# A change to a kernel

A Trainium2 kernel in Tile for eight cores. Each change is traced through the code before it is run; then its result is given, and at the end why.

## The inputs

From the reference program:

~~~python
D_MODEL = 1024
BATCH = 1
SEQ = 512
DEPTH = 2
GRID_W = 64
CTX_LEN = 256
D_MIX = D_MODEL
N_GROUPS_MIX = 4
GROUP_W = D_MIX // N_GROUPS_MIX
D_FF = 4 * D_MODEL
NORM_EPS = 1e-6
GN_EPS = 1e-5
CONV_K = 31
CONV_NORM_GROUPS = 4
RW_HEAD = 64
RW_HEADS = GROUP_W // RW_HEAD
RW_DECAY_LORA = 64
RW_A_LORA = 64
RW_GATE_LORA = 128
RW_LNX_EPS = 64e-5
POOL_WINDOWS = (2, 4, 8, 16)
POOL_CH = GROUP_W // len(POOL_WINDOWS)
MLA_HEADS = 4
MLA_NOPE = 64
MLA_ROPE = 32
MLA_V = 64
MLA_Q_RANK = 256
MLA_KV_RANK = 128
ROPE_BASE = 10000.0
Q_BLOCK = 128
N_CONV_IN = 2 * GROUP_W
N_POOL_IN = GROUP_W
N_Q_IN = MLA_Q_RANK
N_RW_IN = 3 * GROUP_W + RW_GATE_LORA + 2 * RW_DECAY_LORA + 2 * RW_A_LORA
N_KV_IN = MLA_KV_RANK + MLA_ROPE
OFF_POOL = N_CONV_IN
OFF_Q = OFF_POOL + N_POOL_IN
OFF_RW = OFF_Q + N_Q_IN
OFF_KV = OFF_RW + N_RW_IN
P_IN = OFF_KV + N_KV_IN
RW_R = 0
RW_K = GROUP_W
RW_V = 2 * GROUP_W
RW_G = 3 * GROUP_W
RW_W = RW_G + RW_GATE_LORA
RW_A = RW_W + 2 * RW_DECAY_LORA
~~~

The reference program's inputs, by name, type and shape, before any split over the cores:

~~~text
x: bfloat16 [1, 512, 1024]
c: bfloat16 [1, 1024]
ctx: bfloat16 [1, 256, 1024]
c_ctx: bfloat16 [1024]
ada_w: bfloat16 [2, 1024, 6144]
ada_b: bfloat16 [2, 6144]
norm1_g: bfloat16 [2, 1024]
norm2_g: bfloat16 [2, 1024]
w_in: bfloat16 [2, 1024, 2336]
w_out: bfloat16 [2, 1024, 1024]
conv_dw: bfloat16 [2, 31, 256]
conv_db: bfloat16 [2, 256]
conv_gn_g: bfloat16 [2, 256]
conv_gn_b: bfloat16 [2, 256]
conv_pw: bfloat16 [2, 256, 256]
pool_w: bfloat16 [2, 4, 64, 64]
pool_scale: bfloat16 [2, 256]
rw_mu_prev: bfloat16 [2, 1152]
rw_mu_next: bfloat16 [2, 1152]
rw_w0: bfloat16 [2, 2, 256]
rw_w2: bfloat16 [2, 2, 64, 256]
rw_a0: bfloat16 [2, 2, 256]
rw_a2: bfloat16 [2, 2, 64, 256]
rw_g2: bfloat16 [2, 128, 256]
rw_kk: bfloat16 [2, 256]
rw_ka: bfloat16 [2, 256]
rw_rk: bfloat16 [2, 4, 64]
rw_lnx_g: bfloat16 [2, 256]
rw_lnx_b: bfloat16 [2, 256]
mla_qn_g: bfloat16 [2, 256]
mla_wuq: bfloat16 [2, 256, 384]
mla_kvn_g: bfloat16 [2, 128]
mla_wukv: bfloat16 [2, 128, 512]
mlp_w1: bfloat16 [2, 1024, 4096]
mlp_w2: bfloat16 [2, 4096, 1024]
final_g: bfloat16 [1024]
~~~

## The kernel

This version passes the check below. Parts that the changes do not touch are left out, as marked.

~~~python
import contextlib
import numpy as np
import ml_dtypes
import concourse.bass as bass
from concourse import mybir
F = mybir.ActivationFunctionType
A = mybir.AluOpType
AX = mybir.AxisListType
BF = mybir.dt.bfloat16
F32 = mybir.dt.float32
G8 = [list(range(8))]
ALL8 = ("core_a", "core_b", "hbm")
HD = ("core_a", "core_b")
CDEC = 0.5 * float(np.exp(-0.5))
def input_shard_spec():
    return {
        "x": (None, ALL8, None),
        "ctx": (None, ALL8, None),
        "ada_w": (None, None, ALL8),
        "ada_b": (None, ALL8),
        "mlp_w1": (None, None, ALL8),
        "mlp_w2": (None, ALL8, None),
# ... lines 23 to 30 left out
def host_tables():
# ... lines 32 to 54 left out
        inv = np.zeros((128, 2, 96))
# ... lines 56 to 62 left out
        hp = (c // 2) % 2
        cf[c, 64 * hp:64 * hp + 64, 258] = 1.0
    return cb.astype(ml_dtypes.bfloat16), cf
def bc(ap, axis, n):
    a = ap.unsqueeze(axis)
    shp = list(a.shape)
    shp[axis] = n
    return a.broadcast_to(shp)
def kernel(tc, ins, outs):
    nc = tc.nc
    V, S, P, T, DQ = nc.vector, nc.scalar, nc.gpsimd, nc.tensor, nc.sync
# ... lines 74 to 79 left out
    QS = [slice(0, 64), slice(64, 128)]
    MAN = {mybir.EngineType.PE, mybir.EngineType.DVE, mybir.EngineType.Activation, mybir.EngineType.Pool}
    SYNC = mybir.DependencyInfo(mybir.DependencyClass.Sync, mybir.DependencyReason.DATA)
    hd64 = (pid // 2) * 64
    d64 = (pid % 2) * 64
    with tc.sbuf_pool(name="sb", bufs=1) as sb, tc.psum_pool(name="pA", bufs=4) as pA, \
            tc.psum_pool(name="pB", bufs=2) as pB, tc.psum_pool(name="pC", bufs=2) as pC:
        def st(name, shape, dt=BF, tag=None):
            return sb.tile(list(shape), dt, name=name, tag=tag or name)
        def pa(dt=F32):
            return pA.tile([128, 512 if dt == F32 else 1024], dt, tag="a", name="psa")
        def pb(dt=F32):
            return pB.tile([128, 512 if dt == F32 else 1024], dt, tag="b", name="psb")
        def pc(dt=F32):
            return pC.tile([128, 512 if dt == F32 else 1024], dt, tag="c", name="psc")
        def mm(out, lhsT, rhs, start=True, stop=True):
            return T.matmul(out, lhsT, rhs, start=start, stop=stop, skip_group_check=True)
        def tr(out, in_, ident):
            return T.transpose(out, in_, ident)
        def act(out, in_, f, **k):
            return S.activation(out, in_, f, **k)
        def tt(out, a, b, op, eng=None):
            return (eng or V).tensor_tensor(out=out, in0=a, in1=b, op=op)
        def ts(out, a, s1, s2, op0, op1=A.bypass, eng=None):
            return (eng or V).tensor_scalar(out, a, s1, s2, op0, op1)
        def stt(out, a, s, b, op0, op1):
            return V.scalar_tensor_tensor(out=out, in0=a, scalar=s, in1=b, op0=op0, op1=op1)
        def exchange(pairs):
            with tc.collective(replica_groups=G8, shared_outs=[o for o, _, _ in pairs], sems=1) as cc:
                (recv,) = cc.sems
                inc = 0
                for o, i, k in pairs:
                    inc += cc.remote_dma_broadcast_einops(o, i, remote_sem=recv, **k)
                cc.wait_inc(recv, inc, acquire=[o for o, _, _ in pairs])
        cin = st("cin", [16, 128])
        DQ.dma_start(out=cin[0:8, :], in_=ins["c"][0].rearrange("(k p) -> k p", p=128))
        S.dma_start(out=cin[8:16, :], in_=ins["c_ctx"][:].rearrange("(k p) -> k p", p=128))
        ident = st("ident", [128, 128])
        S.dma_start(out=ident[:], in_=id_d[:, :])
        r128 = lambda ap: ap.rearrange("l (k p) -> k l p", p=128)
        RA = st("prowA", [32, 2, 128])
# ... lines 121 to 124 left out
        S.dma_start(out=RA[16:22], in_=r128(ins["ada_b"]))
        S.dma_start(out=RA[0:8], in_=r128(ins["norm1_g"]))
        S.dma_start(out=RA[8:16], in_=r128(ins["norm2_g"]))
# ... lines 128 to 136 left out
        TRI = cb[:, 0:128]
# ... lines 138 to 141 left out
        I2 = cb[:, 448:512]
# ... lines 143 to 147 left out
        ones64 = st("ones64", [128, 64])
# ... lines 149 to 163 left out
        pb3 = st("pb3", [128, 3, 771])
# ... lines 165 to 186 left out
        SEG = ((0, 0, 64), (1, 64, 96))
        def load_params():
            R = st("prow", [85, 2, 128])
# ... lines 190 to 200 left out
            SW = {}
# ... lines 202 to 227 left out
        def load_poolw():
            for g in range(4):
                o = 64 * (g % 2)
                DQ.dma_start(out=SW["poolw"][o:o + 64, :, g // 2, o:o + 64], in_=ins["pool_w"][:, g].rearrange("l p c -> p l c"))
        def conv_diags(l, eng):
            cvd = st("cvd", [128, 62, 64])
            for j in range(0, 62, 16):
                n = min(16, 62 - j)
                tt(cvd[:, j:j + n, :], bc(I2, 1, n), bc(pars[:, l, j:j + n], 2, 64), A.mult, eng=eng)
            return cvd
        def load_in(l, dep=None):
            W = {}
            wi = ins["w_in"][l].rearrange("(k p) c -> p k c", p=128)
            W["rwg"] = st("w_rwg", [128, 8, 1152])
            for k in range(0, 8, 2):
                later(dep, W["rwg"][:, k:k + 2, :], wi[:, k:k + 2, 1024:2176])
            W["qkv"] = st("w_qkv", [128, 8, 416])
            later(dep, W["qkv"][:, :, 0:256], wi[:, :, 768:1024])
            later(dep, W["qkv"][:, :, 256:416], wi[:, :, 2176:2336])
            for nm in ("w2d", "a2d", "w0", "poolw"):
                W[nm] = SW[nm][:, l]
            return W
        def load_cp(l, W):
            wi = ins["w_in"][l].rearrange("(k p) c -> p k c", p=128)
            W["cp"] = st("w_cp", [128, 8, 768], tag="big2")
            for k in range(0, 8, 4):
                DQ.dma_start(out=W["cp"][:, k:k + 4, :], in_=wi[:, k:k + 4, 0:768])
        def later(dep, out, in_):
            d = DQ.dma_start(out=out, in_=in_)
            if dep is not None:
                tc.add_manual_dep(d.ins, dep.ins.name, SYNC, reason="weights behind the exchange")
        def load_mix(l, W, dep):
            W["wukv"] = st("wukv", [128, 512])
            later(dep, W["wukv"][:], ins["mla_wukv"][l])
            W["wuq"] = st("wuq", [128, 2, 384])
            later(dep, W["wuq"][:], ins["mla_wuq"][l].rearrange("(k p) c -> p k c", p=128))
            W["g2"] = st("g2", [128, 256])
            later(dep, W["g2"][:], ins["rw_g2"][l])
            W["pw"] = st("pw", [128, 2, 256])
            later(dep, W["pw"][:], ins["conv_pw"][l].rearrange("(k p) c -> p k c", p=128))
        def load_out(l, W, dep):
            W["out"] = st("w_out", [128, 8, 1024])
            wo = ins["w_out"][l].rearrange("(k p) c -> p k c", p=128)
            for k in range(0, 8, 2):
                later(dep, W["out"][:, k:k + 2, :], wo[:, k:k + 2, :])
        def load_mlp(l, W, dep):
            W["w1"] = st("w1", [128, 8, 512])
            w1 = ins["mlp_w1"][l].rearrange("(k p) c -> p k c", p=128)
            W["w2"] = st("w2", [128, 4, 1024])
            w2 = ins["mlp_w2"][l].rearrange("(k p) c -> p k c", p=128)
            for k in range(2):
                later(dep, W["w1"][:, 4 * k:4 * k + 4, :], w1[:, 4 * k:4 * k + 4, :])
            for k in range(2):
                later(dep, W["w2"][:, 2 * k:2 * k + 2, :], w2[:, 2 * k:2 * k + 2, :])
        def ada(l):
# ... lines 283 to 300 left out
            return m6, gm
        def rms_rep(n, pool=pa):
            sq = st("sq", [128, 8, 96])
            act(sq[:, :, 0:n], x[:, :, 0:n], F.Square)
            p = pool()
            for k in range(8):
                mm(p[0:n, 0:1], sq[:, k, 0:n], ones_c[:], start=(k == 0), stop=(k == 7))
            v = st("rv", [96, 1], F32)
            ts(v[0:n], p[0:n, 0:1], 1.0 / 1024, 1e-6, A.mult, A.add)
            r = st("rr", [96, 1], F32)
            tt(r[0:n], v[0:n], mhalf[0:n, 0:1], A.pow, eng=P)
            dg = st("dg", [96, 96], F32)
            ts(dg[0:n, 0:n], identf[0:n, 0:n], r[0:n], None, A.mult)
            p2 = pool()
            mm(p2[:, 0:n], ones_f[0:n, :], dg[0:n, 0:n])
            return p2
        def norm_mod(dst, pieces, gmi, m6, jb, n, done, lo=None):
# ... lines 318 to 322 left out
            R = rms_rep(n)
# ... lines 324 to 337 left out
        def resid(po, m0, nm, a0, pc, m6, jg):
            tmp = st("rtmp", [128, 8, 64], F32, tag="hid")
            for s, a, b in pc:
                t = tmp[:, 0:nm, 0:b - a]
                xs = x[:, m0:m0 + nm, a:b]
                tt(t, po[:, :, a - a0:b - a0], bc(m6[:, jg, m0:m0 + nm, s], 2, b - a), A.mult)
                last = tt(xs, xs, t, A.add)
            return last
        def layer(l, W, m6, gm, hooks):
            NT = 96 if l == 0 else 64
            HT = NT // 2
# ... lines 349 to 351 left out
            NB = 3 if l == 0 else 2
# ... lines 353 to 358 left out
            wwa = wr[:, :, 896:1152].rearrange("p k (a d c) -> p k d a c", a=2, d=2)
            def fm(ps, j, w):
                for k in range(8):
                    wk = w(k)
                    if len(wk.shape) == 2:
                        mm(ps[:, 96 * j:96 * j + 96], wk, h[:, k, :], start=(k == 0), stop=(k == 7))
                    else:
                        for a in range(2):
                            mm(ps[64 * a:64 * a + 64, 96 * j:96 * j + 96], wk[:, a], h[:, k, :], start=(k == 0), stop=(k == 7))
# ... lines 368 to 396 left out
            with (tc.issue_after(hooks["prev"].ins) if hooks["prev"] else contextlib.nullcontext()):
                dgs = []
                for g in range(3):
                    M = 128
# ... lines 401 to 420 left out
            def rope(dst, src, nh, n, tmpname, eng=V):
                t1 = st(tmpname + "a", [96, nh, 32], F32)
                t2 = st(tmpname + "b", [96, nh, 32], F32)
                tt(t1[0:n], src, bc(cosT[0:n], 1, nh), A.mult, eng=eng)
                for a in range(2):
                    for j in range(2):
                        o, q_ = 16 * a + 8 * j, 16 * a + 8 * (1 - j)
                        tt(t2[0:n, :, o:o + 8], src[:, :, q_:q_ + 8], bc(sinT[0:n, o:o + 8], 1, nh), A.mult, eng=eng)
                tt(dst, t1[0:n], t2[0:n], A.add, eng=eng)
            def stack(dst, src, lo_at, eng=V):
                hi = [j for j in range(3) if j != lo_at]
                for j in hi:
                    eng.tensor_copy(dst[:, :, j, :], src)
                tt(dst[:, :, lo_at, :], src, dst[:, :, hi[0], :], A.subtract, eng=eng)
            kv = {}
            def kv_thread():
# ... lines 437 to 447 left out
                QN = st("QN", [128, 3, 2, 96])
# ... lines 449 to 469 left out
            def own_thread():
                tcg = st("tcg", [128, 192], F32)
                act(tcg[:], p3_[:, 192:384], F.Tanh, scale=0.5)
                stt(own[:, 0:2, :].rearrange("p a t -> p (a t)"), tcg[:], 1.0, p3_[:, 0:192], A.add, A.mult)
                yield
                p4_ = pc()
                for a in range(2):
                    fm(p4_, a, lambda k: W["cp"][:, k, 512 + 128 * a:640 + 128 * a])
                fm(p4_, 2, lambda k: wr[:, k, 768:896])
                S.copy(own[:, 2:5, :].rearrange("p a t -> p (a t)"), p4_[:, 0:288])
                exchange([(Eall[:, 1:9], own[:], dict(repeat="R p f t -> S p R f t"))])
# ... lines 481 to 495 left out
            def local_thread():
                u5 = st("u5", [128, 5, 3, 62])
                def nslot(s, a):
                    return Eall[:, bass.ds(pid + s, 1), :, a:a + 15].rearrange("p o f t -> p (o f) t")
# ... lines 500 to 553 left out
                for a in range(2):
                    for j in range(31):
                        for q in QS:
                            mm(pcv[q, 96 * a:96 * a + NT], hooks["cvd"][q, 2 * j + a, :], uc[q, a, 0:NB, j:j + 32], start=(j == 0), stop=(j == 30))
                        if j % 6 == 5:
                            yield
# ... lines 560 to 562 left out
                for a in range(2):
                    tr(pt[0:NT, 128 * a:128 * a + 128], cv[:, a, 0:NT], ident[:])
                yield
                xh = groupnorm(pt[0:NT, 0:256], 1e-5, "cg_")
                yield
                pt2 = pc(BF)
                for a in range(2):
                    tr(pt2[:, 96 * a:96 * a + NT], xh[0:NT, 128 * a:128 * a + 128], ident[0:NT, 0:NT])
                gh = st("gh", [128, 4], F32)
                ts(gh[:], par[:, 64:68], 0.5, None, A.mult)
                yield
                zc = st("zc", [128, 2, 96], F32)
# ... lines 575 to 589 left out
            def att_thread():
# ... lines 591 to 595 left out
                for hh in range(4):
                    o = 64 * (hh % 2)
                    tr(pt[o:o + 64, 128 * (hh // 2):128 * (hh // 2) + 128], wkv4[:, hh, 0, :], ident[:])
                wukT = st("wukT", [128, 2, 128])
                S.copy(wukT[:].rearrange("p a c -> p (a c)"), pt[:, 0:256])
                def hilo(dst, ps):
                    f = st("hlf", [128, 2, 96], F32, tag="tcg")
                    S.copy(f[:, :, 0:NT], ps)
                    S.copy(dst[0], f[:, :, 0:NT])
                    tt(dst[1], f[:, :, 0:NT], dst[0], A.subtract, eng=P)
# ... lines 606 to 618 left out
                for e in range(2):
# ... lines 620 to 622 left out
                    q = slice(64 * e, 64 * e + 64)
                    for hp in range(2):
                        for a in range(2):
                            mm(pqa[:, 96 * hp:96 * hp + NT], wukT[q, hp, :], qn2[q, a, hp, 0:NT], start=(a == 0), stop=(a == 1))
                    qd = qab[:].rearrange("p a (hp e) t -> p a hp e t", e=2)
                    hilo((qd[:, 0, :, e, 0:NT], qd[:, 1, :, e, 0:NT]), pqa[:, 0:192].rearrange("p (a t) -> p a t", t=96)[:, :, 0:NT])
                yield
# ... lines 630 to 643 left out
                for hh in range(4):
                    tr(pt[0:96, 96 * hh:96 * hh + NT], qst[0:NT, hh].rearrange("p a c -> p (a c)"), ident[0:NT, 0:NT])
                qrT = st("qrT", [96, 4, 96])
                V.tensor_copy(qrT[:, :, 0:NT], pt[0:96, 0:384].rearrange("p (h t) -> p h t", t=96)[:, :, 0:NT])
                PT = st("PT", [96, 8, 384], tag="hid")
                NP = 384 if l == 0 else 256
                def score(dst, n_, hh, t0, t1, r0, r1, k0, k1):
                    a, b = ((qab[:, 0, hh, t0:t1], ckv[:, r0:r1, 0, k0:k1]), (qab[:, 1, hh, t0:t1], ckv[:, r0:r1, 0, k0:k1]),
                            (qab[:, 0, hh, t0:t1], ckv[:, r0:r1, 1, k0:k1]), (qrT[:, hh, t0:t1], krT[:, r0:r1, k0:k1]))[n_]
                    return mm(dst, a, b, start=(n_ == 0), stop=(n_ == 3))
                def softmax(parts, name, pr):
                    mx = st("mx" + name, [128, 3], F32)
                    sm = st("sm" + name, [128, 3], F32)
                    for i, (ps, d) in enumerate(parts):
                        V.tensor_reduce(mx[:, i:i + 1], ps, AX.X, A.max)
                    if len(parts) == 2:
                        tt(mx[:, 0:1], mx[:, 0:1], mx[:, 1:2], A.max)
                    ts(mx[:, 2:3], mx[:, 0:1], -sc, None, A.mult)
                    for i, (ps, d) in enumerate(parts):
                        act(d, ps.rearrange("p (r t) -> p r t", r=d.shape[1]), F.Exp, scale=sc, bias=mx[:, 2:3], accum_out=sm[:, i:i + 1])
                    if len(parts) == 2:
                        tt(sm[:, 0:1], sm[:, 0:1], sm[:, 1:2], A.add)
                    V.reciprocal(sm[:, 2:3], sm[:, 0:1])
                    return sm[:, 2:3]
                def flip(pr, o):
                    pt = pb(BF)
                    for r in range(8):
                        tr(pt[0:96, 128 * r:128 * r + 128], pr[:, r, :], ident[:])
                    V.tensor_copy(PT[:, :, o:o + 128], pt[0:96, :].rearrange("p (r t) -> p r t", r=8))
                yield
                inv = {}
                for hp in range(2):
                    s1, s2 = pb(), pb()
                    for s_, r_ in ((s1, 0), (s2, 4)):
                        for n_ in range(4):
                            for e in range(2):
                                first = score(s_[64 * e:64 * e + 64, 0:384], n_, 2 * hp + e, 0, 64, r_, r_ + 4, 0, 96)
                                if hp == e == r_ == n_ == 0:
                                    hooks["gathered"](first)
                            if n_ % 2:
                                yield
                    pr = sb.tile([128, 8, 96], BF, name="pr", tag="pr", bufs=2)
                    inv[hp] = softmax([(s1[:, 0:384], pr[:, 0:4, :]), (s2[:, 0:384], pr[:, 4:8, :])], f"l{hp}", pr)
                    yield
                    flip(pr, 128 * hp)
                    yield
                if l == 0:
                    s1 = pb()
                    for hh in range(4):
                        pass
                    for n_ in range(4):
                        for hh in range(4):
                            score(s1[32 * hh:32 * hh + 32, 0:256], n_, hh, 64, 96, 0, 8, 64, 96)
                    yield
                    prc = sb.tile([128, 8, 96], BF, name="pr", tag="pr", bufs=2)
                    P.memset(prc[:], 0.0)
                    inv[2] = softmax([(s1[:, 0:256], prc[:, :, 64:96])], "c", prc)
                    yield
                    flip(prc, 256)
                yield
                pol = pb()
                for r in range(8):
                    mm(pol[:, 0:NP], ckt[:, r, :], PT[:, r, 0:NP], start=(r == 0), stop=(r == 7))
                ol = st("ol", [128, 384])
                S.copy(ol[:, 0:NP], pol[:, 0:NP])
                yield
                yat = st("yat", [128, 2, 96])
                po = pb()
                for hp in range(2):
                    for e in range(2):
                        hh = 2 * hp + e
                        mm(po[64 * e:64 * e + 64, 64 * hp:64 * hp + 64], ol[:, 64 * hh:64 * hh + 64], wkv4[:, hh, 1, :])
                yield
                yt = st("yt", [128, 3, 64])
                for hp in range(2):
                    act(yt[:, hp, :], po[:, 64 * hp:64 * hp + 64], F.Copy, scale=inv[hp])
                if l == 0:
                    poc = pb()
                    for hh in range(4):
                        mm(poc[32 * hh:32 * hh + 32, 0:64], ol[:, 256 + 32 * hh:288 + 32 * hh], wkv4[:, hh, 1, :])
                    act(yt[:, 2, :], poc[:, 0:64], F.Copy, scale=inv[2])
                for hp in range(2):
                    pt = pb(BF)
                    for e in range(2):
                        q = slice(64 * e, 64 * e + 64)
                        tr(pt[q, 0:64], yt[q, hp, :], ident[q, q])
                    S.copy(yat[:, hp, 0:64], pt[:, 0:64])
                if l == 0:
                    pt = pb(BF)
                    tr(pt[0:64, 0:128], yt[:, 2, :], ident[:])
                    for hh in range(4):
                        S.copy(yat[64 * (hh % 2):64 * (hh % 2) + 64, hh // 2, 64:96], pt[0:64, 32 * hh:32 * hh + 32])
                yd["yat"] = yat
            def runs(r, g, o, n):
                if o + 128 * n <= 771:
                    return pb3[r, g, o:o + 128 * n].rearrange("q (i u) -> q i u", u=128)[:, :, 0:64]
                return pb3[r, g, o - 64:o - 64 + 128 * n].rearrange("q (i u) -> q i u", u=128)[:, :, 64:128]
            def shift2(g):
                z = [pa(), pa()]
                for i0, n, o in ((0, 2, 0), (2, 4, 257)):
                    for t in range(3):
                        for p in range(2):
                            for r in range(2):
                                mm(z[r][QS[p], 64 * i0:64 * i0 + 64 * n], dgs[g][QS[r], t, :], runs(QS[r], g, o + 64 * p + t, n), start=(t == 0), stop=(t == 2))
                return z
            lo = slice(64, 128)
            SVf = st("SVf", [128, 12, 64])
            SVb = st("SVb", [128, 12, 64])
            BV = st("BV", [128, 12, 64])
            v = lambda t: t[lo, 0:384].rearrange("p (i t) -> p i t", t=64)
            par2 = lambda t, p: t[lo].rearrange("v (i p) t -> v i p t", p=2)[:, :, p, :]
            v3 = lambda t: t[:].rearrange("p (i t) -> p i t", t=64)
            p3 = lambda t: t[:, 0:384].rearrange("p (i t) -> p i t", t=64)
            rkb = st("rkb", [128, 64])
            ts(rkb[:], hdc(3).broadcast_to([128, 64]), 1.0, None, A.mult)
            a0h = st("a0h", [128, 1], F32)
            ts(a0h[:], hdc(2), 0.5, None, A.mult)
            hka = st("hka", [128, 2], F32)
            ts(hka[:, 0:1], hdc(1), -1.0, 1.0, A.mult, A.add)
            def value_thread():
                for p in range(2):
                    pv_ = pc()
                    for i in range(6):
                        c = 2 * i + p
                        o = (0 if c < 4 else 1) + 64 * c
                        for t in range(3):
                            mm(pv_[lo, 64 * i:64 * i + 64], pb3[:, 2, o + t:o + t + 64], dgs[2][:, t, :], start=(t == 0), stop=(t == 2))
                    S.copy(par2(SVf, p), v(pv_))
                    yield
                P.tensor_copy(SVb[lo], SVf[lo])
                for p in range(2):
                    pk = pc()
                    for i in range(6):
                        mm(pk[lo, 64 * i:64 * i + 64], BK[QS[p], i, 1, :], Rt[QS[p], i, :])
                    tt(par2(base, p)[:, :, 0:64], v(pk), bc(mINC[lo], 1, 6), A.mult)
                    yield
                    pbn = pc()
                    for i in range(6):
                        mm(pbn[lo, 64 * i:64 * i + 64], rkd[QS[p], 64 * i:64 * i + 64], rkb[QS[p], :])
                    tt(par2(BV, p), v(pbn), par2(SVf, p), A.mult)
                    yield
                    pk = pc()
                    for i in range(6):
                        mm(pk[lo, 64 * i:64 * i + 64], BK[QS[p], i, 1, :], I2[QS[p], :])
                    S.copy(par2(base, p)[:, :, 64:128], v(pk))
                    P.tensor_copy(base[0:64].rearrange("v (i p) t -> v i p t", p=2)[:, :, p, 0:64], Rt[QS[p]])
                    yield
                for p in range(2):
                    pe = pc()
                    for i in range(6):
                        mm(pe[0:64, i:i + 1], lw[QS[p], i, :], ones_c[QS[p], :])
                    act(EC[:, :, p], pe[0:64, 0:6], F.Exp)
                ECv = EC[:].rearrange("v i p -> v (i p)")
                ts(ECf[:], ECv, dsel[0:64, 0:1], None, A.mult)
                ts(ECb[:], ECv, dsel[0:64, 1:2], None, A.mult)
                yield
                for c0 in (0, 6):
                    pbv = pc()
                    for c in range(c0, c0 + 6):
                        mm(pbv[0:64, 64 * (c - c0):64 * (c - c0) + 64], BV[lo, c, :], I2[lo, :])
                    S.copy(YB[:, 1, c0:c0 + 6, :].rearrange("p c t -> p (c t)"), pbv[0:64, 0:384])
                    yield
            EC = st("EC", [64, 6, 2], F32)
            ECf = st("ECf", [64, 12], F32)
            ECb = st("ECb", [64, 12], F32)
            YB = st("YB", [64, 2, 12, 64])
            threads = dict(kv=kv_thread(), own=own_thread(), loc=local_thread(), att=att_thread(), val=value_thread())
            def fill(nm, n=1):
                for _ in range(n):
                    if next(threads[nm], 0) == 0:
                        return
            def drain():
                for _ in range(64):
                    fill("att")
                    fill("loc")
            fill("kv", 2)
            fill("own")
            zw, za = shift2(0)
            fill("kv")
            th = st("th", [128, 384])
            act(th[:], zw[:, 0:384], F.Tanh)
# ... lines 825 to 828 left out
            S.copy(zks[:], zk[:, 0:384])
            fill("kv")
            pw_ = pa()
            mm(pw_[:, 0:384], ones_r[:], bc(W["w0"], 1, 6), start=True, stop=False)
            for i in range(6):
                for q in QS:
                    mm(pw_[q, 64 * i:64 * i + 64], th[q, 64 * i:64 * i + 64], W["w2d"][q], start=False, stop=True)
            pal = pa()
            for q in QS:
                mm(pal[q, 0:384], W["a2d"][q], zal[q, :])
            sg = st("sgw", [128, 384])
            act(sg[:], pw_[:, 0:384], F.Tanh, scale=0.5)
            kkr = st("kkr", [128, 384])
            ts(kkr[:], zks[:], hdc(0), None, A.mult)
            sqk = st("sqk", [128, 384])
            tt(sqk[:], kkr[:], kkr[:], A.mult)
            tha = st("tha", [128, 384])
            act(tha[:], pal[:, 0:384], F.Tanh, scale=0.5, bias=a0h[:])
            zrs = st("zrs", [128, 384], tag="Uo")
            S.copy(zrs[:], zr[:, 0:384])
            lw = st("lw", [128, 6, 64])
            ts(lw[:].rearrange("p i k -> p (i k)"), sg[:], -CDEC, -CDEC, A.mult, A.add)
            ssk = pa()
            for i in range(6):
                for q in QS:
                    mm(ssk[q, i:i + 1], sqk[q, 64 * i:64 * i + 64], ones_c[q, :])
            Eis = st("Eis", [128, 6, 128])
            Ein = st("Ein", [128, 6, 64])
            for hh in range(2):
                pl = pa()
                for i in range(3):
                    for q in QS:
                        mm(pl[q, 128 * i:128 * i + 128], lw[q, 3 * hh + i, :], TRI[q, :])
                plv = pl[:, 0:384].rearrange("p (i c) -> p i c", c=128)
                act(Ein[:, 3 * hh:3 * hh + 3, :], plv[:, :, 0:64], F.Exp, scale=-1.0)
                act(Eis[:, 3 * hh:3 * hh + 3, :], plv, F.Exp)
            fill("kv", 2)
            fill("own")
            av = st("av", [128, 384], tag="sgw")
            ts(av[:], tha[:], 0.5, 0.5, A.mult, A.add)
            uv = st("uv", [128, 384], tag="th")
            ts(uv[:], av[:], hdc(1), hka[:, 0:1], A.mult, A.add)
            kd = st("kd", [128, 384])
            tt(kd[:], zks[:], uv[:], A.mult)
            t1 = st("t1", [128, 384], tag="zal")
            tt(t1[:], kkr[:], av[:], A.mult)
            D2 = st("D2", [128, 6], F32)
            ts(D2[:], ssk[:, 0:6], 1e-24, None, A.max)
            V.reciprocal(D2[:], D2[:])
            dD = st("dD", [128, 6, 64])
            tt(dD[:], bc(I2, 1, 6), bc(D2[:], 2, 64), A.mult)
            pD = pa()
            for q in QS:
                mm(pD[q, 0:384], ones64[q, :], dD[q].rearrange("p i t -> p (i t)"))
            fill("att", 2)
            kkn = st("kkn", [128, 384])
            tt(kkn[:], kkr[:], pD[:, 0:384], A.mult)
            AR = st("AR", [128, 6, 2, 64])
            BK = st("BK", [128, 6, 2, 64])
            At = AR[:, :, 0, :]
            Rt = AR[:, :, 1, :]
            rkd = st("rkd", [128, 384])
            tt(rkd[:], zrs[:], kd[:], A.mult, eng=P)
            def mmp(f, lhsT, rhs, i0=0, n=6):
                ps = pa()
                w = rhs(0, QS[0]).shape[-1]
                for i in range(i0, i0 + n):
                    for q in QS:
                        mm(ps[q, w * (i - i0):w * (i - i0) + w], lhsT(i, q), rhs(i, q))
                return ps[:, 0:w * n].rearrange("p (i t) -> p i t", t=w)
            sel = lambda t: (lambda i, q: t[q, i, :])
            flat2 = lambda t: (lambda i, q: t[q, i].rearrange("p a t -> p (a t)"))
            Q = st("Q0", [128, 6, 64])
            U = st("U0", [128, 6, 64])
            Uo = st("Uo", [128, 6, 64])
            AA = st("AA", [128, 6, 128])
            Z = st("Z0", [128, 6, 128])
            M1 = st("M1", [128, 6, 64])
            pus, pvs = [], []
            for hh in range(2):
# ... lines 909 to 912 left out
                tt(Rt[:, sl], v3(zrs)[:, sl], Eis[:, sl, 0:64], A.mult)
                pvs.append(mmp(0, lambda i, q: AR[q, i, 0, :], flat2(BK), 3 * hh, 3))
                pus.append(mmp(0, lambda i, q: BK[q, i, 0, :], flat2(AR), 3 * hh, 3))
            zraw = st("zraw", [128, 6, 128], tag="Z1")
            for hh in range(2):
                sl = slice(3 * hh, 3 * hh + 3)
                tt(Q[:, sl, :], pvs[hh][:, :, 0:64], bc(mQA[:, 0:64], 1, 3), A.mult)
                tt(U[:, sl, :], pus[hh][:, :, 0:64], bc(mUR[:, 0:64], 1, 3), A.mult)
                S.copy(AA[:, sl, 64:128], pvs[hh][:, :, 64:128])
                S.copy(zraw[:, sl, :], pus[hh])
            fill("att", 1)
            tt(M1[:], Q[:], bc(I2, 1, 6), A.add)
            tt(Uo[:], zraw[:, :, 0:64], bc(mUo, 1, 6), A.mult, eng=P)
            tt(Z[:, :, 0:64], zraw[:, :, 64:128], bc(mINC, 1, 6), A.mult, eng=P)
            tt(AA[:, :, 64:128], AA[:, :, 64:128], bc(mQA[:, 64:128], 1, 6), A.mult, eng=P)
            def ev(name, ps, eng, add=None):
                t = st(name, [128, 6, 64], tag=dict(N1="U0", NT1="Q0", N2="U2", NT2="Q2", NT4="U4", M2="tha", M3="kkr").get(name, name))
                if add is not None:
                    tt(t[:], ps, add[:], A.add)
                elif eng is S:
                    S.copy(t[:], ps)
                else:
                    V.tensor_copy(t[:], ps)
                return t
            def zstep(lhsT, Zi, name, neg=False):
                Zn = st(name, [128, 6, 128], tag=dict(Z2="Z0").get(name, name))
                for hh in range(2):
                    sl = slice(3 * hh, 3 * hh + 3)
                    pz = mmp(0, sel(lhsT), sel(Zi), 3 * hh, 3)
                    if neg:
                        stt(Zn[:, sl, :], Zi[:, sl, :], -1.0, pz, A.mult, A.subtract)
                    else:
                        tt(Zn[:, sl, :], pz, Zi[:, sl, :], A.add)
                return Zn
            pu, pv = mmp(0, sel(Q), sel(U)), mmp(0, sel(U), sel(Q))
            fill("val")
            U2, Q2 = ev("U2", pu, S), ev("Q2", pv, V)
            pT = pc(BF)
            for i in range(6):
                for q in QS:
                    tr(pT[q, 64 * i:64 * i + 64], BK[q, i, 0, :], ident[q, q])
                    tr(pT[q, 384 + 64 * i:448 + 64 * i], AR[q, i, 0, :], ident[q, q])
            S.copy(Z[:, :, 64:128], pT[:, 0:384].rearrange("p (i t) -> p i t", t=64))
            S.copy(AA[:, :, 0:64], pT[:, 384:768].rearrange("p (i t) -> p i t", t=64))
            pu, pv = mmp(0, sel(Q2), sel(U2)), mmp(0, sel(U2), sel(M1))
            fill("val")
            U4, M2 = ev("U4", pu, S), ev("M2", pv, V, M1)
            M3 = ev("M3", mmp(0, sel(U4), sel(M2)), V, M2)
            fill("att")
            pn, pnt = mmp(0, sel(M3), sel(Uo)), mmp(0, sel(Uo), sel(M3))
            N, NT_ = ev("N1", pn, S), ev("NT1", pnt, V)
            Z1 = st("Z1", [128, 6, 128])
            for hh in range(2):
                pz = mmp(0, sel(M3), sel(Z), 3 * hh, 3)
                (S.copy if hh else V.tensor_copy)(Z1[:, 3 * hh:3 * hh + 3, :], pz)
            fill("val")
            fill("att")
            pn, pnt = mmp(0, sel(NT_), sel(N)), mmp(0, sel(N), sel(NT_))
            N2, NT2 = ev("N2", pn, S), ev("NT2", pnt, S)
            Z2 = zstep(NT_, Z1, "Z2")
            fill("val")
            fill("att")
            NT4 = ev("NT4", mmp(0, sel(N2), sel(NT2)), S)
            fill("val")
            fill("att")
            Z3 = zstep(NT2, Z2, "Z1")
            fill("val", 4)
            fill("att")
            Z = zstep(NT4, Z3, "Z2", neg=True)
            fill("val", 9)
            fill("att")
            Wt = st("Wt", [128, 12, 128])
            Wv = Wt[:].rearrange("q (g i p) t -> q g i p t", p=2, g=2)
            pwg = []
            for g in range(2):
                pws = [pc(), pc()] if g else [pa(), pa()]
                for ii in range(3):
                    for p in range(2):
                        mm(pws[p][:, 128 * ii:128 * ii + 128], ident[:], base[:, 6 * g + 2 * ii + p, :], start=(ii == 0), stop=False)
                pwg.append(pws)
            for g in range(2):
                pws = pwg[g]
                for ii in range(3):
                    for p in range(2):
                        mm(pws[p][:, 128 * ii:128 * ii + 128], AA[QS[p], 3 * g + ii, :], Z[QS[p], 3 * g + ii, :], start=False, stop=True)
                V.tensor_copy(Wv[:, g, :, 0, :], pws[0][:, 0:384].rearrange("q (i t) -> q i t", t=128))
                S.copy(Wv[:, g, :, 1, :], pws[1][:, 0:384].rearrange("q (i t) -> q i t", t=128))
# ... lines 1000 to 1002 left out
            ob = [3, 2, 1, 0] + list(range(11, 3, -1))
            pys = [pa(), pa()]
            begun = set()
            def y_part(c, lhsT, rhs):
                b = c // 6
                mm(pys[b][0:64, 64 * (c % 6):64 * (c % 6) + 64], lhsT, rhs, start=(b not in begun), stop=True)
                begun.add(b)
            for n in range(12):
                cf_, cb_ = of[n], ob[n]
                if n < 11:
                    pf, pbk = pa(), pa()
                    mm(pf[0:64, 0:64], Wt[:, cf_, 64:128], SVf[:, cf_, :])
                    ts(SVf[0:64, of[n + 1], :], pf[0:64, 0:64], ECf[:, cf_:cf_ + 1], None, A.mult)
                    mm(pbk[0:64, 0:64], Wt[:, cb_, 64:128], SVb[:, cb_, :])
                    act(SVb[0:64, ob[n + 1], :], pbk[0:64, 0:64], F.Copy, scale=ECb[:, cb_:cb_ + 1])
                y_part(cf_, SVf[:, cf_, :], Wt[:, cf_, 0:64])
                y_part(cb_, SVb[0:64, cb_, :], Wt[0:64, cb_, 0:64])
                if n < 11:
                    fill("loc" if n % 2 else "att", 1)
            S.copy(YB[:, 0, 0:6, :].rearrange("p c t -> p (c t)"), pys[0][0:64, 0:384])
            V.tensor_copy(YB[:, 0, 6:12, :].rearrange("p c t -> p (c t)"), pys[1][0:64, 0:384])
            YR = st("YR", [64, 8, 2, 96])
            prs = [(YR[:, :, a, 0:64], YB[:, a, 4:12, :], dict(rearrange="R v S t -> S v R t")) for a in range(2)]
            if l == 0:
                prs += [(YR[:, :, a, 64:96], YB[:, a, 0:4, :].rearrange("v c (u t) -> v (c u) t", t=32),
                         dict(rearrange="R v S t -> S v R t")) for a in range(2)]
            exchange(prs)
            drain()
            ycv, ypl, yat = yd["ycv"], yd["ypl"], yd["yat"]
            nm = 512 // NT if l else 4
            pos = []
            def out_part(po, m0, parts, first):
                for m in range(m0, m0 + nm):
                    for k, src in parts:
                        mm(po[:, NT * (m - m0):NT * (m - m0) + NT], W["out"][:, k, 128 * m:128 * m + 128], src[:, k % 2, 0:NT],
                           start=(first and m == m0 and k == 0), stop=(k == 3))
            for m0 in range(0, 8, nm):
                pos.append(pb())
                out_part(pos[-1], m0, ((0, ycv), (1, ycv), (4, ypl), (5, ypl), (6, yat), (7, yat)), True)
            ms_.__exit__(None, None, None)
            yrp = pa()
            for hh in range(4):
                for d in range(2):
                    mm(yrp[0:NT, 64 * hh:64 * hh + 64], YR[:, 2 * hh + d, 0, 0:NT], I2[0:64, :], start=(d == 0), stop=(d == 1))
            xhr = groupnorm(yrp[0:NT, 0:256], 64e-5, "rg_")
            pbs = pa()
            for hh in range(4):
                for d in range(2):
                    mm(pbs[64 * (hh % 2):64 * (hh % 2) + 64, 96 * (hh // 2):96 * (hh // 2) + NT], I2[0:64, :], YR[:, 2 * hh + d, 1, 0:NT], start=(d == 0), stop=(d == 1))
            pt = pa(BF)
            for a in range(2):
                tr(pt[:, 96 * a:96 * a + NT], xhr[0:NT, 128 * a:128 * a + 128], ident[0:NT, 0:NT])
            yrw = st("yrw", [128, 2, 96])
            yrt = st("yrt", [128, 2, 96], F32)
# ... lines 1057 to 1059 left out
            tt(yrw[:, :, 0:NT], yrt[:, :, 0:NT], yd["gate"][:, :, 0:NT], A.mult)
            hooks["mixed"]()
            for i, po in enumerate(pos):
                out_part(po, nm * i, ((2, yrw), (3, yrw)), False)
                resid(po[:, 0:nm * NT].rearrange("p (m t) -> p m t", t=NT), nm * i, nm, 0, [sg for sg in SEG if sg[1] < NT], m6, 2)
            PCS = [[(0, 0, 48)], [(0, 48, 64), (1, 64, 96)]] if l == 0 else [[(0, 0, 32)], [(0, 32, 64)]]
# ... lines 1066 to 1068 left out
            def send(c):
                exchange([(blk[c], h2[c][:], dict(repeat="R p k t -> S p R k t"))])
            n2last = norm_mod(lambda a, b: h2[a // HT][:, :, a % HT:a % HT + b - a], PCS, gm[:, 1], m6, 3, NT, send)
            hooks["normed2"](n2last)
            NC = 8 * HT
            hid = st("hid", [128, 4, 2, 8, HT])
            for c in range(2):
                for m in range(4):
                    ph = pa()
                    for k in range(8):
                        first = mm(ph[:, 0:NC], W["w1"][:, k, 128 * m:128 * m + 128], blk[c][:, :, k, :], start=(k == 0), stop=(k == 7))
                        if c == m == k == 0:
                            hooks["gathered2"](first)
                    rl = sb.tile([128, 384], BF, name="rl", tag="rl", bufs=3)
                    act(rl[:, 0:NC], ph[:, 0:NC], F.Relu)
                    tt(hid[:, m, c].rearrange("p r t -> p (r t)"), rl[:, 0:NC], rl[:, 0:NC], A.mult)
            mo = st("mo", [128, 2, 8, 8, HT], tag="big2")
            for c in range(2):
                for m in range(8):
                    ph = pa()
                    for k in range(4):
                        mm(ph[:, 0:NC], W["w2"][:, k, 128 * m:128 * m + 128], hid[:, k, c].rearrange("p r t -> p (r t)"), start=(k == 0), stop=(k == 3))
                    dst = mo[:, c, :, m, :]
                    src = ph[:, 0:NC].rearrange("p (r t) -> p r t", t=HT)
                    if m % 2:
                        S.copy(dst, src)
                    else:
                        V.tensor_copy(dst, src)
                exchange([(blk[c], mo[:, c], dict(rearrange="R p S m t -> S p R m t"))])
            for c in range(2):
                pr = pb()
                for r in range(8):
                    mm(pr[:, 0:NC], ident[:], blk[c][:, r], start=(r == 0), stop=(r == 7))
                hooks["end"] = resid(pr[:, 0:NC].rearrange("p (m t) -> p m t", t=HT), 0, 8, HT * c, PCS[c], m6, 5)
        m60, gm0 = ada(0)
        pars, parM, SW = load_params()
# ... lines 1105 to 1108 left out
        aw1, nx, cvds = {}, {}, {}
        def normed0(inst):
            with tc.issue_after(inst.ins):
                hk0["cvd"] = conv_diags(0, V)
        def gathered0(inst):
            load_out(0, W0, inst)
            aw1["t"] = st("ada_w", [128, 8, 768], tag="big2")
            src = ins["ada_w"][1].rearrange("(k p) c -> p k c", p=128)
            for m in range(3):
                later(inst, aw1["t"][:, :, 256 * m:256 * m + 256], src[:, :, 256 * m:256 * m + 256])
            load_mlp(0, W0, inst)
            nx["W"] = load_in(1, inst)
        def mixed0():
            nx["mod"] = ada(1)
        def gathered2_0(inst):
            load_mix(1, nx["W"], inst)
            load_out(1, nx["W"], inst)
        def normed2_0(inst):
            with tc.issue_after(inst.ins):
                hk1["cvd"] = conv_diags(1, V)
        hk0 = dict(prev=None, normed2=normed2_0, normed=normed0, gathered=gathered0, mixed=mixed0, gathered2=gathered2_0)
        hk1 = dict(normed2=lambda i: None, normed=lambda i: None, gathered=lambda i: load_mlp(1, nx["W"], i), mixed=lambda: None, gathered2=lambda i: None)
        layer(0, W0, m60, gm0, hk0)
        load_cp(1, nx["W"])
        hk1["prev"] = hk0["end"]
        layer(1, nx["W"], *nx["mod"], hk1)
        R = rms_rep(64)
        xo = st("xo", [128, 8, 64], tag="h")
        xr = st("xr", [128, 8, 96], F32, tag="YB")
        tt(xr[:, :, 0:64], x[:, :, 0:64], bc(R[:, 0:64], 1, 8), A.mult)
        for k in range(8):
            ts(xo[:, k, :], xr[:, k, 0:64], pars[:, 0, 77 + k:78 + k], None, A.mult)
        pt = pa(BF)
        for k in range(8):
            tr(pt[0:64, 128 * k:128 * k + 128], xo[:, k, :], ident[:])
        om = st("om", [64, 1024], tag="ckt")
        V.tensor_copy(om[:], pt[0:64, 0:1024])
        oall = st("oall", [64, 8, 1024], tag="w_out")
        exchange([(oall[:], om[:], dict(repeat="R p f -> S p R f"))])
        DQ.dma_start(out=outs[0][0].rearrange("(r p) f -> p r f", p=64), in_=oall[:])
~~~

## The check

Each version is built for the chip and then run in the instruction-level simulator with its race detector on. The run must end, and the outputs must be finite and agree with the reference within bounds. A version can fail by a data race, a semaphore race, a deadlock, NaN or inf, wrong values, a read of memory that it has not written, or a refusal by the build. The simulator fills memory that was never written with NaN and refuses most reads of bytes that still belong to an earlier tile. Tile gives a tile its slot at its first write; tiles of one tag take their slots in the order in which the code first writes them, while other ready work may be reordered; a deadlock over slots is found when the kernel is built.

## Change 1, to the kernel above

~~~diff
--- before.py
+++ after.py
@@ -656,11 +656,13 @@
                     sm = st("sm" + name, [128, 3], F32)
                     for i, (ps, d) in enumerate(parts):
                         V.tensor_reduce(mx[:, i:i + 1], ps, AX.X, A.max)
+                        yield
                     if len(parts) == 2:
                         tt(mx[:, 0:1], mx[:, 0:1], mx[:, 1:2], A.max)
                     ts(mx[:, 2:3], mx[:, 0:1], -sc, None, A.mult)
                     for i, (ps, d) in enumerate(parts):
                         act(d, ps.rearrange("p (r t) -> p r t", r=d.shape[1]), F.Exp, scale=sc, bias=mx[:, 2:3], accum_out=sm[:, i:i + 1])
+                        yield
                     if len(parts) == 2:
                         tt(sm[:, 0:1], sm[:, 0:1], sm[:, 1:2], A.add)
                     V.reciprocal(sm[:, 2:3], sm[:, 0:1])
@@ -683,7 +685,7 @@
                             if n_ % 2:
                                 yield
                     pr = sb.tile([128, 8, 96], BF, name="pr", tag="pr", bufs=2)
-                    inv[hp] = softmax([(s1[:, 0:384], pr[:, 0:4, :]), (s2[:, 0:384], pr[:, 4:8, :])], f"l{hp}", pr)
+                    inv[hp] = yield from softmax([(s1[:, 0:384], pr[:, 0:4, :]), (s2[:, 0:384], pr[:, 4:8, :])], f"l{hp}", pr)
                     yield
                     flip(pr, 128 * hp)
                     yield
@@ -697,7 +699,7 @@
                     yield
                     prc = sb.tile([128, 8, 96], BF, name="pr", tag="pr", bufs=2)
                     P.memset(prc[:], 0.0)
-                    inv[2] = softmax([(s1[:, 0:256], prc[:, :, 64:96])], "c", prc)
+                    inv[2] = yield from softmax([(s1[:, 0:256], prc[:, :, 64:96])], "c", prc)
                     yield
                     flip(prc, 256)
                 yield
@@ -747,6 +749,8 @@
                                 mm(z[r][QS[p], 64 * i0:64 * i0 + 64 * n], dgs[g][QS[r], t, :], runs(QS[r], g, o + 64 * p + t, n), start=(t == 0), stop=(t == 2))
                 return z
             lo = slice(64, 128)
+            DM, DC = 1, 1
+            wsrc = hooks["wsrc"]
             SVf = st("SVf", [128, 12, 64])
             SVb = st("SVb", [128, 12, 64])
             BV = st("BV", [128, 12, 64])
@@ -862,7 +866,15 @@
                 plv = pl[:, 0:384].rearrange("p (i c) -> p i c", c=128)
                 act(Ein[:, 3 * hh:3 * hh + 3, :], plv[:, :, 0:64], F.Exp, scale=-1.0)
                 act(Eis[:, 3 * hh:3 * hh + 3, :], plv, F.Exp)
+            D2 = st("D2", [128, 6], F32)
+            ts(D2[:], ssk[:, 0:6], 1e-24, None, A.max)
+            V.reciprocal(D2[:], D2[:])
+            dD = st("dD", [128, 6, 64])
+            tt(dD[:], bc(I2, 1, 6), bc(D2[:], 2, 64), A.mult)
             fill("kv", 2)
+            pD = pa()
+            for q in QS:
+                mm(pD[q, 0:384], ones64[q, :], dD[q].rearrange("p i t -> p (i t)"))
             fill("own")
             av = st("av", [128, 384], tag="sgw")
             ts(av[:], tha[:], 0.5, 0.5, A.mult, A.add)
@@ -872,15 +884,7 @@
             tt(kd[:], zks[:], uv[:], A.mult)
             t1 = st("t1", [128, 384], tag="zal")
             tt(t1[:], kkr[:], av[:], A.mult)
-            D2 = st("D2", [128, 6], F32)
-            ts(D2[:], ssk[:, 0:6], 1e-24, None, A.max)
-            V.reciprocal(D2[:], D2[:])
-            dD = st("dD", [128, 6, 64])
-            tt(dD[:], bc(I2, 1, 6), bc(D2[:], 2, 64), A.mult)
-            pD = pa()
-            for q in QS:
-                mm(pD[q, 0:384], ones64[q, :], dD[q].rearrange("p i t -> p (i t)"))
-            fill("att", 2)
+            fill("att", 1)
             kkn = st("kkn", [128, 384])
             tt(kkn[:], kkr[:], pD[:, 0:384], A.mult)
             AR = st("AR", [128, 6, 2, 64])
@@ -889,9 +893,13 @@
             Rt = AR[:, :, 1, :]
             rkd = st("rkd", [128, 384])
             tt(rkd[:], zrs[:], kd[:], A.mult, eng=P)
-            def mmp(f, lhsT, rhs, i0=0, n=6):
+            def warm(ps, n):
+                for _ in range(n):
+                    mm(ps[:, 0:512], ident[:], wsrc[:, 0:512])
+            def mmp(d, lhsT, rhs, i0=0, n=6):
                 ps = pa()
                 w = rhs(0, QS[0]).shape[-1]
+                warm(ps, d)
                 for i in range(i0, i0 + n):
                     for q in QS:
                         mm(ps[q, w * (i - i0):w * (i - i0) + w], lhsT(i, q), rhs(i, q))
@@ -920,7 +928,6 @@
                 tt(U[:, sl, :], pus[hh][:, :, 0:64], bc(mUR[:, 0:64], 1, 3), A.mult)
                 S.copy(AA[:, sl, 64:128], pvs[hh][:, :, 64:128])
                 S.copy(zraw[:, sl, :], pus[hh])
-            fill("att", 1)
             tt(M1[:], Q[:], bc(I2, 1, 6), A.add)
             tt(Uo[:], zraw[:, :, 0:64], bc(mUo, 1, 6), A.mult, eng=P)
             tt(Z[:, :, 0:64], zraw[:, :, 64:128], bc(mINC, 1, 6), A.mult, eng=P)
@@ -938,49 +945,46 @@
                 Zn = st(name, [128, 6, 128], tag=dict(Z2="Z0").get(name, name))
                 for hh in range(2):
                     sl = slice(3 * hh, 3 * hh + 3)
-                    pz = mmp(0, sel(lhsT), sel(Zi), 3 * hh, 3)
+                    pz = mmp(DM if hh == 0 else 0, sel(lhsT), sel(Zi), 3 * hh, 3)
                     if neg:
                         stt(Zn[:, sl, :], Zi[:, sl, :], -1.0, pz, A.mult, A.subtract)
                     else:
                         tt(Zn[:, sl, :], pz, Zi[:, sl, :], A.add)
                 return Zn
-            pu, pv = mmp(0, sel(Q), sel(U)), mmp(0, sel(U), sel(Q))
-            fill("val")
+            pu, pv = mmp(DM, sel(Q), sel(U)), mmp(0, sel(U), sel(Q))
             U2, Q2 = ev("U2", pu, S), ev("Q2", pv, V)
             pT = pc(BF)
             for i in range(6):
                 for q in QS:
                     tr(pT[q, 64 * i:64 * i + 64], BK[q, i, 0, :], ident[q, q])
                     tr(pT[q, 384 + 64 * i:448 + 64 * i], AR[q, i, 0, :], ident[q, q])
+            pu, pv = mmp(DM, sel(Q2), sel(U2)), mmp(0, sel(U2), sel(M1))
+            U4, M2 = ev("U4", pu, S), ev("M2", pv, V, M1)
             S.copy(Z[:, :, 64:128], pT[:, 0:384].rearrange("p (i t) -> p i t", t=64))
             S.copy(AA[:, :, 0:64], pT[:, 384:768].rearrange("p (i t) -> p i t", t=64))
-            pu, pv = mmp(0, sel(Q2), sel(U2)), mmp(0, sel(U2), sel(M1))
             fill("val")
-            U4, M2 = ev("U4", pu, S), ev("M2", pv, V, M1)
-            M3 = ev("M3", mmp(0, sel(U4), sel(M2)), V, M2)
-            fill("att")
-            pn, pnt = mmp(0, sel(M3), sel(Uo)), mmp(0, sel(Uo), sel(M3))
+            M3 = ev("M3", mmp(DM, sel(U4), sel(M2)), V, M2)
+            fill("val")
+            pn, pnt = mmp(DM, sel(M3), sel(Uo)), mmp(0, sel(Uo), sel(M3))
             N, NT_ = ev("N1", pn, S), ev("NT1", pnt, V)
             Z1 = st("Z1", [128, 6, 128])
             for hh in range(2):
                 pz = mmp(0, sel(M3), sel(Z), 3 * hh, 3)
                 (S.copy if hh else V.tensor_copy)(Z1[:, 3 * hh:3 * hh + 3, :], pz)
-            fill("val")
             fill("att")
-            pn, pnt = mmp(0, sel(NT_), sel(N)), mmp(0, sel(N), sel(NT_))
+            pn, pnt = mmp(DM, sel(NT_), sel(N)), mmp(0, sel(N), sel(NT_))
             N2, NT2 = ev("N2", pn, S), ev("NT2", pnt, S)
             Z2 = zstep(NT_, Z1, "Z2")
+            fill("att")
             fill("val")
+            NT4 = ev("NT4", mmp(DM, sel(N2), sel(NT2)), S)
+            fill("val")
+            Z3 = zstep(NT2, Z2, "Z1")
             fill("att")
-            NT4 = ev("NT4", mmp(0, sel(N2), sel(NT2)), S)
             fill("val")
+            Z = zstep(NT4, Z3, "Z2", neg=True)
             fill("att")
-            Z3 = zstep(NT2, Z2, "Z1")
-            fill("val", 4)
-            fill("att")
-            Z = zstep(NT4, Z3, "Z2", neg=True)
-            fill("val", 9)
-            fill("att")
+            fill("val", 3)
             Wt = st("Wt", [128, 12, 128])
             Wv = Wt[:].rearrange("q (g i p) t -> q g i p t", p=2, g=2)
             pwg = []
@@ -1011,14 +1015,18 @@
                 cf_, cb_ = of[n], ob[n]
                 if n < 11:
                     pf, pbk = pa(), pa()
+                    warm(pf, DC)
                     mm(pf[0:64, 0:64], Wt[:, cf_, 64:128], SVf[:, cf_, :])
                     ts(SVf[0:64, of[n + 1], :], pf[0:64, 0:64], ECf[:, cf_:cf_ + 1], None, A.mult)
                     mm(pbk[0:64, 0:64], Wt[:, cb_, 64:128], SVb[:, cb_, :])
                     act(SVb[0:64, ob[n + 1], :], pbk[0:64, 0:64], F.Copy, scale=ECb[:, cb_:cb_ + 1])
                 y_part(cf_, SVf[:, cf_, :], Wt[:, cf_, 0:64])
                 y_part(cb_, SVb[0:64, cb_, :], Wt[0:64, cb_, 0:64])
+                if n < 2:
+                    fill("val")
                 if n < 11:
-                    fill("loc" if n % 2 else "att", 1)
+                    fill("loc")
+                    fill("att")
             S.copy(YB[:, 0, 0:6, :].rearrange("p c t -> p (c t)"), pys[0][0:64, 0:384])
             V.tensor_copy(YB[:, 0, 6:12, :].rearrange("p c t -> p (c t)"), pys[1][0:64, 0:384])
             YR = st("YR", [64, 8, 2, 96])
@@ -1126,10 +1134,11 @@
         def normed2_0(inst):
             with tc.issue_after(inst.ins):
                 hk1["cvd"] = conv_diags(1, V)
-        hk0 = dict(prev=None, normed2=normed2_0, normed=normed0, gathered=gathered0, mixed=mixed0, gathered2=gathered2_0)
+        hk0 = dict(prev=None, wsrc=pb3[:].rearrange("p a t -> p (a t)"), normed2=normed2_0, normed=normed0, gathered=gathered0, mixed=mixed0, gathered2=gathered2_0)
         hk1 = dict(normed2=lambda i: None, normed=lambda i: None, gathered=lambda i: load_mlp(1, nx["W"], i), mixed=lambda: None, gathered2=lambda i: None)
         layer(0, W0, m60, gm0, hk0)
         load_cp(1, nx["W"])
+        hk1["wsrc"] = hk0["wsrc"]
         hk1["prev"] = hk0["end"]
         layer(1, nx["W"], *nx["mod"], hk1)
         R = rms_rep(64)
~~~

### Trace

1. Inventory, in diff order.
 - `softmax` gains `yield`s and becomes a generator; its two call sites use `yield from`. It touches mx/sm/pr and pool tag "b".
 - `DM, DC = 1, 1` and `wsrc = hooks["wsrc"]` are added.
 - D2, dD and pD move ahead of later fills; pD takes a slot of tag "a".
 - `fill("att", 2)` becomes 1.
 - `warm` is added. `mmp`'s first parameter becomes a count of 512-column matmuls into the fresh bank.
 - A `fill("att", 1)` is removed before M1.
 - The fills of "val" and "att" through the inversion chain are rearranged. The Z/AA copies from pT move after the next `mmp` pair.
 - The recurrence gains `warm(pf, DC)`, `fill("val")` for n < 2, and both loc and att on each trip.
 - `hk0` and `hk1` gain "wsrc", a flat view of pb3.

2. `softmax` as a generator: is its return value kept? `inv[hp] = yield from softmax(...)` receives `sm[:, 2:3]`, and so does `inv[2]`. For a two-part call there are four added yields; for "c" there are two. `drain()` gives att 64 fills, far above the printed number of att yields, so `yd["yat"]` is set before `ycv, ypl, yat = ...`. s1 and s2 now stay live over more switches, and both are of tag "b" with two slots. The next pb in att is in `flip`, after the last act has read s1/s2. Parts of local_thread and att_thread are left out, so whether another thread asks for tag "b" in between is not guessed at.

3. The move of D2/dD/pD: are the inputs there? `ts(D2[:], ssk[:, 0:6], ...)` follows the ssk matmuls. dD reads `I2` and D2. pD is written by both q halves from `ones64` and dD, then read by `tt(kkn[:], kkr[:], pD[:, 0:384], ...)`. Moving it earlier crosses no writer of kkr or dD in the printed code. After ssk, the two pl banks are read by the Ein/Eis activations, and pD is the fourth tag "a" allocation of that run, so it needs no slot whose reader comes after it. Closed.

4. `warm`: does it spoil a result? `mm(ps[:, 0:512], ident[:], wsrc[:, 0:512])` has K=128, M=128, N=512 fp32: 2048 bytes, exactly one bank. It uses start=True, and each useful matmul after it on the same bank in `mmp` also has start=True with disjoint columns per half. The Trainium skill's PSUM page says a first matmul clears bits over the bank and quadrants, overwrites its own columns and leaves other data alone. Each useful group here is a single matmul, so no partial sum is lost. For w=64, n=6, columns 0:384 of both halves are overwritten; for w=128, n=3, also 384. Readers take only `ps[:, 0:w * n]`. For pf, `pf[0:64, 0:64]` is overwritten before `ts` reads it. Matmuls complete in program order, by the skill's TensorE page.

5. `wsrc`: who writes it? It is `pb3[:]` flattened to 2313 columns, of which 0:512 lie in row group 0 (771 wide). pb3 is filled by left-out lines. `shift2(0)` reads group 0 on all partitions: for i0=0, o=0, p=0, t=0..2 the runs cover 0..65 and 128..193; p=1 covers 64..129 and 192..257; with o=257 the rest up to 770. Their union is 0..770, so columns 0:512 have already been read there. `hk1["wsrc"]` is assigned before `layer(1, ...)`. Closed.

6. The pT move: does anything read Z or AA between? The next `mmp` pair reads Q2, U2 and M1; ev writes U4 and M2. Z is read first by `mmp(0, sel(M3), sel(Z), ...)`, after `S.copy(Z[:, :, 64:128], ...)`. After the transposes AA is read only at the Wt stage. pT holds one of two pc slots while no fill runs between its transposes and the copies. Closed.

7. The "val" fills: are there enough? The yields of `value_thread` are counted from its printed body.
 - 1, 2: SVf for p=0, 1.
 - 3, 4, 5: SVb copy with base 0:64, BV, base 64:128, for p=0.
 - 6, 7, 8: base 0:64, BV, base 64:128, for p=1.
 - 9: pe, `act(EC...)`, `ts(ECf[:], ...)`, `ts(ECb[:], ...)`.
 - 10, 11: `S.copy(YB[:, 1, c0:c0 + 6, :]...)` for c0=0 and 6.
 So eleven pieces must run. The earlier version gave 1+1+1+1+1+4+9 = 18, which covers all eleven before Wt.

8. The new count up to Wt: after the AA copy 1, after M3 2, after Z2 3, after NT4 4, after Z3 5, after Z `fill("val", 3)` 8. Eight pieces are done: SVf, SVb, BV and base are complete, so `mm(pws[p]..., base[:, ...])` reads written data. Piece 9 has not run. Could a left-out stretch hold the missing fill? Before the definition of `threads` none is possible. The three gaps between it and the recurrence are four lines before `S.copy(zks...)` (zal, zr, zk and zks must be made there), four at the top of the hh loop (sl, At and BK), and three before `ob` (`of` and presumably the state's start values). Nothing printed puts a "val" fill there; those lines are unseen.

9. The recurrence at n=0: cf_ = of[0], cb_ = 3. In order: warm, the pf matmul, then `ts(SVf[0:64, of[n + 1], :], pf[0:64, 0:64], ECf[:, cf_:cf_ + 1], None, A.mult)`. Then `act(SVb[0:64, ob[n + 1], :], ..., scale=ECb[:, cb_:cb_ + 1])`. Only after the two y_part calls does `if n < 2: fill("val")` run piece 9, which writes ECf and ECb for the first time. In layer 0, `ECf = st("ECf", [64, 12], F32)` has no earlier writer at all: the st call writes nothing. Tile takes dependencies from code order, so the later `ts(ECf...)` is no producer for the read. The operand is memory without a write.

10. Trip n=1 then runs piece 10 (YB half for c 0..5). Trips 2 to 10 have no val fill, and `drain()` fills only "att" and "loc". Piece 11 never runs, so `YB[:, 1, 6:12, :]` is never written, yet `prs` sends `YB[:, a, 4:12, :]` with a=1. This second shortfall has the same kind and arrives later.

11. Other places, briefly. The removed att fills are made up by one per trip of eleven plus drain. pA in the loop still holds pys twice plus pf and pbk, which is four.

12. Weighing. The warm matmuls, the softmax split and the moves all close. The shortage of val pieces does not: on every schedule the n=0 scale reads ECf and ECb before any write, and an unwritten YB half follows. If the simulator let the values through, NaN would spread, but the unwritten read comes first. The only thing that could rescue it is an unseen fill in a left-out stretch. The forecast is a read of never-written memory.

Verdict before the run: it reads memory that it has not written, or goes out of bounds (chance of passing: 10 in 100).

### Result

The version read memory that it had not written, or went out of bounds.

~~~text
concourse.bass_interp.WorkerFailure: Worker process crashed during simulation: 1 (exit code 1), 2 (exit code 1), 3 (exit code 1), 4 (exit code 1), 5 (exit code 1), 6 (exit code 1), 7 (exit code 1), 8 (exit code 1)
Worker 1 raised RuntimeError: Attempt to read data for sbuf tensor ECb_579 (id: 77) accessed memory that's uninitialized
(The other workers' errors are in this exception's `raised`, and on stderr.)
~~~

## Trying a fix

Steps 8 to 10 found it: `ECb_579` is `ECb`, read as a scale at n=0 while piece 9, its first writer, waits behind that read. One more fill after `Z` supplies piece 9; the two fills in the trips then run pieces 10 and 11, completing `YB`.

~~~diff
--- before.py
+++ after.py
@@ -985,5 +985,5 @@
             Z = zstep(NT4, Z3, "Z2", neg=True)
             fill("att")
-            fill("val", 3)
+            fill("val", 4)
             Wt = st("Wt", [128, 12, 128])
             Wv = Wt[:].rearrange("q (g i p) t -> q g i p t", p=2, g=2)
~~~

Nine val pieces now precede the recurrence, so ECf and ECb are written before n=0; trips 0 and 1 run the two YB halves, making eleven. Each piece evacuates its own tag "c" bank before it yields, so slots should not run short. What remains is a fault the crash hid, in the left-out lines of the loc and att threads. That weighs little. Chance of passing: 87 in 100.

The patched version passed the check.

The pass confirms that nine "val" pieces before the recurrence and two in its first trips suffice in the simulator, and no second fault in tag "b" or in the left-out thread lines appeared; the version was not run on a chip. The patch cures the fault. It keeps the whole change and gives up only the wish to leave piece 9 to the recurrence. The extra `fill("val")` could also stand earlier, provided that each piece then finds its inputs written and a tag "c" slot free. Between the two `for g in range(2)` loops that fill and read `pwg` it could not stand, because the second pair in `pwg` holds both slots of tag "c" until the later loop reads them.

## Why change 1 failed

The deciding rule comes from the code: a generator's instructions exist only once it is resumed, so a producer inside an unresumed piece cannot order or feed a read written earlier. Before the change, 18 fills stood ahead of `Wt` for eleven pieces, and that surplus protected both `ECb` and `YB`.

A chip would be harmed too, though this was not run: the state would be scaled by whatever those bytes held, and the eleventh piece would never write its half of `YB`, which the exchange sends all the same.

The trace in hindsight. The forecast was right, and steps 7 to 9 decided it. Step 9 named both `ECf` and `ECb`; the message names `ECb`. Step 8 left open a hidden "val" fill in left-out lines; the message settles that none brought piece 9 forward. Step 10's second fault, `YB[:, 1, 6:12, :]` unwritten, likely lay behind the first and was not reached; the patched version does not have it, since 9+2 = 11. The slot reasoning in steps 2 and 3 rests partly on left-out thread lines, and the pass of the patched version, which keeps both edits, settles it for the simulator.

To carry over. When a change redistributes the calls that resume a generator emitting instructions, count its yields and the resumes before each first reader of its outputs, and check that the total also runs the last piece.
